# A change to a kernel

A Trainium2 kernel in raw Bass. Each change is traced through the code before it is run; then its result is given, and at the end why.

## The inputs

From the reference program:

~~~python
D_MODEL = 1024
BATCH = 1
SEQ = 256
DEPTH = 2
MOBA_HEAD_DIM = 128
MOBA_HEADS = D_MODEL // (2 * MOBA_HEAD_DIM)
MOBA_BLOCK = 256
MOBA_TOPK = 3
MOBA_QBLOCK = 32
GLA_DV = 128
GLA_HEADS = D_MODEL // (2 * GLA_DV)
GLA_DK = GLA_DV // 2
GLA_GATE_RANK = 16
GLA_GATE_NORM = 16.0
GLA_CHUNK = 64
GDN_DK = 128
GDN_DV = 128
GDN_HEADS = D_MODEL // GDN_DV
GDN_CONV = 4
GDN_CHUNK = 64
RPE_BUCKETS = 32
RPE_MAX_DIST = 2048
N_EXPERTS = 64
TOP_K = 6
N_GROUPS = 8
TOPK_GROUPS = 4
D_EXPERT = 256
D_SHARED = 256
ROUTED_SCALE = 2.5
MOE_BLOCK = 128
DEEPNORM_ALPHA = float((2 * DEPTH) ** 0.25)
DEEPNORM_BETA = float((8 * DEPTH) ** -0.25)
LN_EPS = 1e-5
NORM_EPS = 1e-6
N_EVEN = (DEPTH + 1) // 2
N_ODD = DEPTH // 2
MOBA_W = MOBA_HEADS * MOBA_HEAD_DIM
GLA_QK_W = GLA_HEADS * GLA_DK
GLA_V_W = GLA_HEADS * GLA_DV
EVEN_SPLITS = (MOBA_W, MOBA_W, MOBA_W, GLA_QK_W, GLA_QK_W, GLA_V_W, GLA_V_W, GLA_GATE_RANK)
EVEN_IN = sum(EVEN_SPLITS)
EVEN_MIX = MOBA_W + GLA_V_W
GRID_W = 64
def setup_inputs(seed=0):
    out = dict(first_inputs(seed))
    for name, value in second_inputs(seed + 1).items():
        if name != "x":
            out[name + "_2"] = value
    return out
def setup_inputs(seed=0):
    import zlib
    import numpy as np
    out = dict(_drawn_inputs(seed))
    spreads = {}
    factors = {'rpe_bias': 4.466,
     'ev_gk_w2': 4.68,
     'ev_gk_b': 8.0,
     'ev_norm': 8.0,
     'od_a_log': 3.877,
     'od_dt_bias': 3.18,
     'od_norm': 21.715,
     'ctx_2': 5.701,
     'b_mod_2': 5.454,
     'pool_scale_2': 5.573,
     'q_norm_g_2': 8.0,
     'k_norm_g_2': 8.0,
     'hy_conv_b_2': 8.0,
     'hy_b1_2': 8.0,
     'hy_b2_2': 5.433,
     'hy_freq_2': 8.0}
    for name, (base, spread) in spreads.items():
        noise = np.random.default_rng([zlib.crc32(name.encode()), seed]).standard_normal(out[name].shape)
        drawn = base * np.exp(spread * noise) if base else spread * noise
        out[name] = jnp.asarray(drawn.astype(out[name].dtype))
    for name, factor in factors.items():
        out[name] = (out[name] * factor).astype(out[name].dtype)
    return out
~~~

## The kernel

This version passes the check below. Parts that the changes do not touch are left out, as marked.

~~~python
import math
from contextlib import ExitStack
import numpy as np
import concourse.bass as bass
from concourse import mybir
F32 = mybir.dt.float32
ACT = mybir.ActivationFunctionType
ALU = mybir.AluOpType
AX = mybir.AxisListType
D = 1024
T = 256
NE = 64
ALPHA = float(4 ** 0.25)
FIXED = 4
TURN = "SS" + "QP" * 3 + "P" + "QP" * 6 + "Q"
BLOCKS = []
for kind in TURN:
    at = BLOCKS[-1][0] + BLOCKS[-1][1] if BLOCKS else 0
    BLOCKS.append((at, 4, 32) if kind == "Q" else (at, 2, 64))
# ... lines 20 to 22 left out
def shape_constants():
# ... lines 24 to 33 left out
    key = np.where(np.arange(NE) < FIXED, 1e6 - 1e5 * np.arange(NE), 63.0 - np.arange(NE))
    rank, rows, light = np.zeros(NE), np.zeros(NE), 0
    heavy = FIXED
    for kind, (p0, n, r) in zip(TURN, BLOCKS):
        for x in range(p0, p0 + n):
            rows[x] = r
            rank[x] = x if kind == "S" else 0
    for kind, (p0, n, r) in zip(TURN, BLOCKS):
        for x in range(p0, p0 + n):
# ... lines 43 to 45 left out
    for kind, (p0, n, r) in zip(TURN, BLOCKS):
        for x in range(p0, p0 + n):
            if kind == "Q":
                rank[x], light = light, light + 1
    blk["krow"] = np.broadcast_to(key, (128, NE))
    blk["rank"] = np.broadcast_to(rank, (128, NE))
    blk["rows"] = np.broadcast_to(rows, (128, NE))
    col = np.zeros((128, 2))
    col[0:NE, 0] = key
    col[0:NE, 1] = 128 * np.arange(NE)
# ... lines 56 to 128 left out
    at, cols, lo = {}, 0, 0
    for n in order:
        at[n] = (cols, blk[n].shape[1])
        cols += blk[n].shape[1]
        if n == first[-1]:
            lo = cols
# ... lines 135 to 147 left out
class Ticks:
# ... lines 149 to 160 left out
    def arrive(self, s, *key):
        self.n[s] = self.n.get(s, 0) + 16
        self.ev.table["landed", key] = (self.ev.sem(s), self.n[s])
        return self.ev.sem(s), 16
# ... lines 165 to 180 left out
        before = self.freed.get(b, ())
# ... lines 182 to 193 left out
        before = self.held.get(s)
# ... lines 195 to 198 left out
def build(nc, A, out, at, lo, tab_at):
    ctx = ExitStack()
    with ctx:
# ... lines 202 to 209 left out
        P, C, V, G, Q = (Ticks(ev, n) for n in ("pe", "act", "dve", "pool", "sp"))
        on = ev.at
# ... lines 212 to 230 left out
        order = sb("order", [1, 2, NE], mybir.dt.int32)
# ... lines 232 to 236 left out
        scr = nc.dram_tensor("scr_tab", [4, 512], F32, kind="Internal")
# ... lines 238 to 246 left out
        conv_w, colv, hyf = F("conv"), F("cols"), F("hyf")
# ... lines 248 to 286 left out
        def place(s):
            return wbuf[:, s, :] if s < 6 else (S(7, 2048), S(8, 2048), flat(wP[:, :, :]), S(1, 2048), S(2, 2048), misc,
                                                hma[:, 2, :], hma[:, 0, :], cst[:, lo:lo + 2048],
                                                cst[:, lo + 2048:lo + 4096])[s - 6]
        def unit(key, a, b):
            return place(slots.of.get(key, 0))[:, 0:a * b].rearrange("p (a b) -> p a b", b=b)
        def next_slot(e, key):
            s, before = slots.take(key)
            if before is not None:
                e.wait_ge(*on("used", before))
            return s
        def load(e, key, src):
            s = next_slot(e, key)
            e.dma_start(place(s)[:, 0:src.shape[1]], src).then_inc(*Q.arrive(f"w{s}", key))
# ... lines 301 to 303 left out
        def proj_f(e, key, n, rhs, freed_by, ready=None):
            u = unit(key, 8, n)
            p = fill_bank(e, key, freed_by)
            e.wait_ge(*on("landed", key))
# ... lines 308 to 315 left out
        def proj_t(e, key, n, lhs, freed_by, ready=None):
            u = unit(key, 8, n)
            p = fill_bank(e, key, freed_by)
            e.wait_ge(*on("landed", key))
# ... lines 320 to 329 left out
        def down(e, key, rhs, first, last):
            u = unit(key, 2, 1024)
            e.wait_ge(*on("landed", key))
            for kk in range(2):
                for j in range(8):
                    i = mm(e, Y(j), u[:, kk, j * 128:j * 128 + 128], rhs[kk], first and kk == 0 and j % 2 == 0,
                           last and kk == 1 and j % 2 == 1, True)
# ... lines 337 to 359 left out
        def out_pe(e, kind, src, ready, res, between=None, order=(0, 1, 2, 3)):
            take_y(e, ("y_res", res))
            for i, q in enumerate(order):
                if ready[q] is not None:
                    e.wait_ge(*on(*ready[q]))
                down(e, (kind, q), [src[:, 2 * q, :], src[:, 2 * q + 1, :]], i == 0, i == 3)
                if between is not None:
                    between(i)
        def out_rows_pe(e, kind, src, ready, res, between=None, order=(0, 1, 2, 3)):
            for i, q in enumerate(order):
# ... lines 370 to 374 left out
                for m in range(2):
                    for f in range(2):
                        for kk in range(2):
                            t = mm(e, YT(m, f), src[:, 2 * q + kk, m * 128:m * 128 + 128], u[:, kk, f * 512:f * 512 + 512],
                                   False, i == 3 and kk == 1, True)
# ... lines 380 to 390 left out
        def rows_pe(e, kind, cols, ready=None):
            for f in range(2):
# ... lines 393 to 395 left out
                for k in range(4):
                    j = 4 * f + k
                    t = mm(e, p[:, k * 128:k * 128 + 128], cols[:, j:j + 1].broadcast_to([128, 128]), ident, k == 0, k == 3,
# ... lines 399 to 407 left out
        def scale_dve(e, kind, q, res, rows):
            u = unit((kind, q), 2, 1024)
            e.wait_ge(*on("landed", (kind, q)))
# ... lines 411 to 425 left out
        def ada_steps(e, tasks):
            for n in tasks:
                c, total = TASKS[n][1], acc[:, n % 2, :]
                for k in range(8):
                    q, i = k // 2, k % 2
                    w = ada_at(n, q)[:, i * 1024:i * 1024 + 1024]
                    if i == 0:
                        e.wait_ge(*on("landed", ("ada", n, q)))
# ... lines 434 to 451 left out
        def ada_load(e, n, q, d, wait):
# ... lines 453 to 455 left out
            e.dma_start(ada_at(n, q), A["ada"][TASKS[n][0], q]).then_inc(*G.arrive(f"ada_w{(4 * n + q) % d}", ("ada", n, q)))
# ... lines 457 to 476 left out
        def ada_dve(e, n):
# ... lines 478 to 481 left out
            src, add = bank("ada_col", n)[:, 0:8], modb[:, r, :]
            if n not in WHOLE:
                src = bank("ada_col", n)[:, 256:512].rearrange("p (j t r) -> p j t r", j=2, t=4)[:, :, :, 0]
                dst, add = (x.rearrange("p (t j) -> p j t", j=2) for x in (dst, add))
            e.scalar_tensor_tensor(dst, src, one, add, ALU.add, ALU.add).then_inc(*V.up("mods", n))
# ... lines 487 to 493 left out
        def start_sp(e):
            e.dma_start(tab[:, :], A["table"]).then_inc(*Q.arrive("in_tab", "tab_in"))
            for n in range(2):
                for q in range(4):
                    e.dma_start(ada_at(n, q), A["ada"][n, q]).then_inc(*Q.arrive(f"in_a{4 * n + q}", ("ada", n, q)))
            e.dma_start(flat(xT[:, :, :]), A["xT"]).then_inc(*Q.arrive("in_x", "x"))
        def start_act(e):
            e.wait_ge(*on("landed", "tab_in"))
# ... lines 502 to 508 left out
        def start_dve(e):
# ... lines 510 to 513 left out
            e.wait_ge(*on("landed", "x"))
# ... lines 515 to 526 left out
        def rstd_act(e, kind, src, sq, eps, ready, rs, rs_free, between=None):
            for i in range(4):
                e.wait_ge(*on(*ready(i)))
                afn(e, sq[:, 2 * i:2 * i + 2, :], src[:, 2 * i:2 * i + 2, :], ACT.Square).then_inc(
# ... lines 531 to 583 left out
        def res_dve(e, kind, vi, l, hbase, hsec, f):
# ... lines 585 to 601 left out
            def turned(m):
                e.wait_ge(*on("n_t", kind, m, 0))
                for j in range(4):
                    o, p = slice(m * 128, m * 128 + 128), bank("n_t", kind, m, 0)[:, j * 128:j * 128 + 128]
# ... lines 606 to 676 left out
        def even_sp(e):
            for n, i in enumerate(E_ORDER):
                if n == 2:
                    e.dma_start(cst[:, 0:lo], A["consts"][:, 0:lo]).then_inc(*Q.arrive("in", "in"))
                load(e, ("e_proj", i), A["ev_glr"] if i == 12 else A["ev_in"][i])
            load_out(e, "e_out", A["ev_out"], E_OUT)
        def even_pool(e):
            e.wait_ge(*on("e_tabc"))
            e.dma_start(scr.ap(), rs_t[0:4, 0, :]).then_inc(*G.arrive("tab", "tab"))
            e.wait_ge(*on("landed", "tab"))
            for qt in range(2):
                src = bass.AP(scr, 128 * (1 - qt), [[1, 128], [512, 4], [1, 256]])
                e.dma_start(hank[:, qt, :, :], src).then_inc(*G.arrive("tab", "hank"))
        def even_pe(e):
# ... lines 691 to 694 left out
            def bias_pe():
                p = fill_bank(e, ("e_tab",), ("e_tabc",))
                e.wait_ge(*on("landed", "in"))
                mm(e, p[0:4, :], rpe33, K("hot")[0:33, :], True, True).then_inc(*P.up("e_tab"))
            def scores(h):
                for qt in range(2):
# ... lines 701 to 706 left out
                    if q == 0:
                        e.wait_ge(*on("landed", "hank"))
# ... lines 709 to 827 left out
        def even_act(e):
# ... lines 829 to 850 left out
            e.wait_ge(*on("landed", "in"))
# ... lines 852 to 870 left out
            rows_act(e, "r0", g_rows, (("landed", "tab"),))
# ... lines 872 to 883 left out
        def even_dve(e):
            def proj(i, dst, rows=128, cols=512, tokens=False):
                e.wait_ge(*on("e_proj", i))
                p = bank("e_proj", i)[0:rows, 0:cols]
# ... lines 888 to 1113 left out
        def by_row(v, q):
            p0, n, rows = BLOCKS[q]
            return v[:, :, p0:p0 + n].unsqueeze(3).broadcast_to([128, 2, n, rows])
        def of_block(v, q):
            return v.rearrange("p m (x r) -> p m x r", r=BLOCKS[q][2])
        def chosen_dve(e, l, q):
            p0, n, rows = BLOCKS[q]
            if q > 1:
                e.wait_ge(*on("m_xg", l, q - 2, 1))
            row = K("iota")[:, 0:rows].unsqueeze(1).unsqueeze(1).broadcast_to([128, 2, n, rows])
            e.tensor_tensor(of_block(m_G[q % 2], q), row, by_row(r_rk, q), ALU.is_equal).then_inc(*V.up("m_G", l, q))
        def shares_dve(e, l, q):
            if q > 1:
                e.wait_ge(*on("m_tt", l, q - 2))
            e.wait_ge(*on("m_G", l, q))
            e.tensor_tensor(of_block(m_PW[q % 2], q), of_block(m_G[q % 2], q), by_row(r_w, q), ALU.mult).then_inc(
                *V.up("m_PW", l, q))
        def gather_pe(e, l, q, half):
            p = fill_bank(e, ("m_xg", l, q, half), ("m_xl", l, q, half))
            e.wait_ge(*on("m_G", l, q))
            for kk in range(4):
                k = 4 * half + kk
                for m in range(2):
                    t = mm(e, p[:, kk * 128:kk * 128 + 128], n_tok[:, m, k * 128:k * 128 + 128], m_G[q % 2][:, m, :],
                           m == 0, m == 1)
            t.then_inc(*P.up("m_xg", l, q, half))
        def gather_act(e, l, q):
            e.wait_ge(*on("m_xg", l, q, 0))
            if q == 1:
                e.wait_ge(*on("m_shv", l, 1))
            for k in range(4):
                t = afn(e, m_xl[q % 2][:, k, :], bank("m_xg", l, q, 0)[:, k * 128:k * 128 + 128], ACT.Identity,
                        scale=comb[:, 2, k:k + 1], bias=comb[:, 3, k:k + 1])
            t.then_inc(*C.up("m_xl", l, q, 0))
        def gather_dve(e, l, q):
            e.wait_ge(*on("m_xg", l, q, 1))
            for k in range(4, 8):
                t = ts(e, m_xl[q % 2][:, k, :], bank("m_xg", l, q, 1)[:, (k - 4) * 128:(k - 4) * 128 + 128],
                       comb[:, 2, k:k + 1], comb[:, 3, k:k + 1], ALU.mult, ALU.add)
            t.then_inc(*V.up("m_xl", l, q, 1))
        def scatter_pe(e, l, q, m):
            for f in range(2):
                e.wait_ge(*on("m_ysc", l, q, f))
                t = mm(e, YT(m, f), m_tp[:, q % 2, 256 + m * 128:384 + m * 128], m_ys[:, q % 2, f * 512:f * 512 + 512],
                       False, q == NB - 1, True)
                if q == NB - 1:
                    t.then_inc(*P.up("y_out", f"m{l}", m, f))
            if m and q < NB - 1:
                t.then_inc(*P.up("m_y", l, q))
            elif m:
                P.also("m_y", l, q)
        def moe_sp(e, l, own, opening):
            out_of = [slots.ids[(slots.i + i) % NS] for i in range(NS)]
            opening = [(out_of[s[1]] if isinstance(s, tuple) else s, x) for s, x in opening]
            begin = [s for s, _ in own] + [s for s, _ in opening]
            cycle = [s for s, _ in own] + [13] + [s for s, _ in opening]
            slots.ids, slots.i = begin + cycle * 14, 0
            opens = dict([*own, *opening, (13, ("m_sh", l, 1, 1))])
            for s, x in opens.items():
                if x is not None:
                    slots.held.pop(s, None)
            def fill(key, src):
                s = next_slot(e, key)
                x = opens.pop(s, None)
                if x is not None:
                    e.wait_ge(*on(*x))
                e.dma_start(place(s)[:, 0:src.shape[1]], src).then_inc(*Q.arrive(f"w{s}", key))
            fill(("m_rt", l), A["router"][l])
            fill(("m_shg", l), A["sh_gu"][l, 0])
            fill(("m_shu", l), A["sh_gu"][l, 1])
            for q, (p0, n, rows) in enumerate(BLOCKS):
                if 0 <= q - SHARED_AT < 8:
                    j = q - SHARED_AT
                    if j > 1:
                        e.wait_ge(*on("m_shy", l, j - 2))
                    e.dma_start(flat(m_shd[j % 2]), A["sh_d"][l, j]).then_inc(*Q.arrive(f"shd{j % 2}", ("m_shd", l, j)))
                if p0 == FIXED:
                    e.wait_ge(*on("m_ord", l))
                rows_of = [bass.ds(0 if ev.dry else v, 128) for v in
                           ([128 * x for x in range(p0, p0 + n)] if p0 < FIXED else
                            [e.value_load(order[0:1, l, x:x + 1], min_val=0, max_val=128 * (NE - 1))
                             for x in range(p0, p0 + n)])]
# ... lines 1196 to 1202 stand in the diff
            p = fill_bank(e, ("m_cnt", l), ("m_key", l))
            e.wait_ge(*on("m_msk", l))
            for m in range(2):
                mm(e, p[0:64, 0:64], ones[:, 0:64], r_msk[:, m, :], m == 0, m == 1)
            for m in range(2):
                t = mm(e, p[0:64, 64:65], r_msk[:, m, :], ones[:, 0:1], m == 0, m == 1)
            t.then_inc(*P.up("m_cnt", l))
            p = fill_bank(e, ("m_rank", l), ("m_rT", l))
            mm(e, p[0:64, 0:128], r_msk[:, 0, :], K("before"), True, True)
            mm(e, p[0:64, 128:256], r_msk[:, 0, :], ones, True, False)
            mm(e, p[0:64, 128:256], r_msk[:, 1, :], K("before"), False, True)
            for m in range(2):
                t = tr(e, p[0:64, 256 + m * 128:384 + m * 128], r_msk[:, m, :])
            t.then_inc(*P.up("m_rank", l))
        def weights_pe(e, l):
            p = fill_bank(e, ("m_selt", l), ("m_sT", l))
            e.wait_ge(*on("m_selr", l))
            for m in range(2):
                t = tr(e, p[0:64, m * 128:m * 128 + 128], r_sel[:, m, :])
            t.then_inc(*P.up("m_selt", l))
        def order_pe(e, l):
            p = fill_bank(e, ("m_perm", l), ("m_tab", l))
            e.wait_ge(*on("m_pi", l))
            e.wait_ge(*on("m_rT", l))
            e.wait_ge(*on("m_sT", l))
            for m in range(2):
                mm(e, p[:, m * 64:m * 64 + 64], r_rT[:, m * 128:m * 128 + 128], r_pi, True, True)
            for m in range(2):
                mm(e, p[:, 128 + m * 64:192 + m * 64], r_sT[:, m * 128:m * 128 + 128], r_pi, True, True)
            mm(e, p[0:1, 256:320], K("kcol")[0:64, 1:2], r_pi, True, True).then_inc(*P.up("m_perm", l))
        def shared_pe(e, l, j):
            e.wait_ge(*on("m_shv", l, 1))
            e.wait_ge(*on("m_shs2", l, j))
            for m in range(2):
                for kk in range(2):
                    t = mm(e, YT(m, j // 4)[:, (j % 4) * 128:(j % 4) * 128 + 128], m_shh[:, kk, m * 128:m * 128 + 128],
                           m_shd[j % 2][:, kk, :], False, False, True)
            t.then_inc(*P.up("m_shy", l, j))
        def moe_pe(e, l, h):
            p = fill_bank(e, ("m_log", l), ("m_exp", l))
            u = unit(("m_rt", l), 8, 64)
            e.wait_ge(*on("landed", ("m_rt", l)))
            for m in range(2):
                for k in range(8):
                    if k % 4 == 0:
                        e.wait_ge(*on("n_h", h, m, k // 4))
                    t = mm(e, p[:, m * 64:m * 64 + 64], hT[:, k, m * 128:(m + 1) * 128], u[:, k, :], k == 0, k == 7)
            t.then_inc(*P.up("m_log", l))
            P.also("used", ("m_rt", l))
            def shared(m, half):
                key = (("m_shg", l), ("m_shu", l))[half]
                u = unit(key, 8, 256)
                e.wait_ge(*on("landed", key))
                for k in range(8):
                    t = mm(e, bank("m_sh", l, m)[:, half * 256:half * 256 + 256], u[:, k, m * 128:m * 128 + 128],
                           hT[:, k, :], k == 0, k == 7)
                t.then_inc(*P.up("m_sh", l, m, half))
                if m == 1:
                    P.also("used", key)
            fill_bank(e, ("m_sh", l, 0), ("m_shv", l, 0))
            shared(0, 0)
            shared(0, 1)
            ranks_pe(e, l)
            fill_bank(e, ("m_sh", l, 1), ("m_shv", l, 1))
            shared(1, 0)
            weights_pe(e, l)
            order_pe(e, l)
            shared(1, 1)
            take_yt(e, f"m{l}")
            for m in range(2):
                for f in range(2):
                    e.wait_ge(*on("n_x", h, m, f))
            gather_pe(e, l, 0, 0)
            add_x_pe(e)
            gather_pe(e, l, 0, 1)
            for q, (p0, n, rows) in enumerate(BLOCKS):
                es = range(p0, p0 + n)
                at = [slice(rows * i, rows * i + rows) for i in range(n)]
                p = fill_bank(e, ("m_gu", l, q), ("m_hh", l, q))
                e.wait_ge(*on("m_xl", l, q, 0))
                for k in range(8):
                    k0 = k // 4 * 4
                    if k == 4:
                        e.wait_ge(*on("m_xl", l, q, 1))
                    for i, x in enumerate(es):
                        u = unit(("m_w", l, x, k0), 4, 512)
                        if k == k0:
                            e.wait_ge(*on("landed", ("m_w", l, x, k0)))
                        t = mm(e, p[at[i], :], m_xl[q % 2][:, k, at[i]], u[:, k - k0, :], k == 0, k == 7, True)
                        if k % 4 == 3:
                            t.then_inc(*P.up("m_gu", l, q, k0, i))
                            P.also("used", ("m_w", l, x, k0))
                P.also("m_gu", l, q, 1)
                if q:
                    scatter_pe(e, l, q - 1, 0)
                if q + 1 < NB:
                    gather_pe(e, l, q + 1, 0)
                if q == 1:
                    p = fill_bank(e, ("m_topt", l), ("m_topr", l))
                    e.wait_ge(*on("m_top", l))
                    tr(e, p[0:1, 0:128], rt8[:, 0, 2, 0:1]).then_inc(*P.up("m_topt", l))
                if 0 <= q - SHARED_AT < 8:
                    shared_pe(e, l, q - SHARED_AT)
                p = fill_bank(e, ("m_tt", l, q), ("m_ttc", l, q))
                e.wait_ge(*on("m_PW", l, q))
                for m in range(2):
                    tr(e, p[:, 256 + m * 128:384 + m * 128], m_PW[q % 2][:, m, :])
                e.wait_ge(*on("m_hh", l, q))
                for i in range(2):
                    t = tr(e, p[:, i * 128:i * 128 + 128], m_hh[:, q % 2, i * 128:i * 128 + 128])
                t.then_inc(*P.up("m_tt", l, q))
                if q:
                    scatter_pe(e, l, q - 1, 1)
                if q + 1 < NB:
                    gather_pe(e, l, q + 1, 1)
                for half in range(2):
                    p = fill_bank(e, ("m_ys", l, q, half), ("m_ysc", l, q, half))
                    e.wait_ge(*on("m_ttc", l, q))
                    for kk in range(2):
                        for i, x in enumerate(es):
# ... lines 1323 to 1328 stand in the diff
                            if kk == 1:
                                t.then_inc(*P.up("m_ys", l, q, half, i))
                                if half == 1:
                                    P.also("used", key)
                    P.also("m_ys", l, q, half)
            for m in range(2):
                scatter_pe(e, l, NB - 1, m)
            over(e, l, over_pe, P)
        def moe_act(e, l):
            e.wait_ge(*on("m_log", l))
            afn(e, r_sc, pair(bank("m_log", l)[:, 0:128]), ACT.Exp, scale=-1.0).then_inc(*C.up("m_exp", l))
            for m in range(2):
                if m:
                    e.wait_ge(*on("m_rank", l))
                    afn(e, r_mT, bank("m_rank", l)[0:64, 256:512], ACT.Copy).then_inc(*C.up("m_mT", l))
                    e.wait_ge(*on("m_selt", l))
                    afn(e, r_sT, bank("m_selt", l)[0:64, 0:256], ACT.Copy).then_inc(*C.up("m_sT", l))
                e.wait_ge(*on("m_sh", l, m, 1))
                afn(e, m_sh[:, m, :], bank("m_sh", l, m)[:, 0:256], ACT.Silu).then_inc(*C.up("m_shs", l, m))
            gather_act(e, l, 0)
            for q in range(NB):
                e.wait_ge(*on("m_gu", l, q, 1))
                if q > 1:
                    e.wait_ge(*on("m_hh", l, q - 2))
                afn(e, m_sg[:, q % 2, :], bank("m_gu", l, q)[:, 0:256], ACT.Silu).then_inc(*C.up("m_sg", l, q))
                if q + 1 < NB:
                    gather_act(e, l, q + 1)
            over(e, l, over_act, C)
            e.preload_act_table_set(LN_EXP)
        def moe_dve(e, l):
            router_dve(e, l)
            def shared(m):
                e.wait_ge(*on("m_shs", l, m))
                e.tensor_tensor(m_shh[:, m, :], bank("m_sh", l, m)[:, 256:512], m_sh[:, m, :], ALU.mult).then_inc(
                    *V.up("m_shv", l, m))
            shared(0)
            order_dve(e, l)
            tables_dve(e, l)
            shares_dve(e, l, 0)
            chosen_dve(e, l, 1)
            shared(1)
            gather_dve(e, l, 0)
            past_dve(e, l)
            for q in range(NB):
                if 0 <= q - SHARED_AT < 8:
                    j = q - SHARED_AT
                    x = m_shd[j % 2]
                    e.wait_ge(*on("landed", ("m_shd", l, j)))
                    e.tensor_tensor(x, x, bc(g_rows[j // 4][:, (j % 4) * 128:(j % 4) * 128 + 128], 2), ALU.mult).then_inc(
                        *V.up("m_shs2", l, j))
                e.wait_ge(*on("m_sg", l, q))
                if q > 1:
                    e.wait_ge(*on("m_tt", l, q - 2))
                e.tensor_tensor(m_hh[:, q % 2, :], bank("m_gu", l, q)[:, 256:512], m_sg[:, q % 2, :],
                                ALU.mult).then_inc(*V.up("m_hh", l, q))
                if q == 1:
                    over_ranks_dve(e, l)
                if q + 2 < NB:
                    chosen_dve(e, l, q + 2)
                if q + 1 < NB:
                    shares_dve(e, l, q + 1)
                e.wait_ge(*on("m_tt", l, q))
                if q > 1:
                    e.wait_ge(*on("m_y", l, q - 2))
                e.tensor_copy(m_tp[:, q % 2, :], bank("m_tt", l, q)[:, :]).then_inc(*V.up("m_ttc", l, q))
                if q + 1 < NB:
                    gather_dve(e, l, q + 1)
                for f in range(2):
                    if q == 0:
                        e.wait_ge(*on("g_rowc", f"m{l}", f))
                    e.wait_ge(*on("m_ys", l, q, f))
                    e.tensor_tensor(m_ys[:, q % 2, f * 512:f * 512 + 512], bank("m_ys", l, q, f)[:, :], g_rows[f],
                                    ALU.mult).then_inc(*V.up("m_ysc", l, q, f))
            over(e, l, over_dve, V)
        o_wT = S(3, 2048)[0:64, 0:256]
        o_hid = S(0, 8, 256).rearrange("p (h m) n -> p h m n", m=2)
        o_hsg = S(1, 2, 256)
        o_wv = S(1, 8, 256)[:, 4:6, :]
        def over(e, l, body, who):
            L = f"m{l}"
# ... lines 1409 to 1412 left out
            with e.If_ne(flag, 0):
# ... lines 1414 to 1417 left out
                e.wait_ge(*on(L + "o_y", NE - 1))
                e.wait_ge(*on(L + "o_h", NE - 1, 1))
                e.wait_ge(*on(L + "o_w", NE - 1))
# ... lines 1421 to 1423 left out
        def over_sp(e, L, l):
            for x in range(NE):
                row = e.value_load(order[0:1, l, x:x + 1], min_val=0, max_val=128 * (NE - 1))
                if x > 1:
                    e.wait_ge(*on(L + "o_y", x - 2))
                for w in range(3):
                    src = A["moe_d"][l] if w == 2 else A["moe_gu"][l, w]
                    e.dma_start(wbuf[:, (x % 2) * 3 + w, :], src[bass.ds(0 if ev.dry else row, 128), :]).then_inc(*Q.arrive(f"{L}o_w{x % 2}", (L, "over", x)))
        def over_pe(e, L, l):
# ... lines 1433 to 1446 left out
            for x in range(NE + 1):
                if x < NE:
# ... lines 1449 to 1452 left out
                    e.wait_ge(*on("landed", (L, "over", x)))
                    for m in range(2):
# ... lines 1455 to 1457 left out
                        for half in range(2):
                            for k in range(8):
                                u = over_unit(x, k // 4)[:, k % 4, half * 256 + m * 128:half * 256 + m * 128 + 128]
                                t = mm(e, ps[n % 3][:, half * 256:half * 256 + 256], u, hT[:, k, :], k == 0, k == 7)
                        t.then_inc(*P.up(L + "o_g", x, m))
                if x:
# ... lines 1464 to 1466 left out
                    for kk in range(2):
                        for m in range(2):
                            for f in range(2):
                                t = mm(e, YT(m, f), o_hid[:, (x - 1) % 4, kk, m * 128:m * 128 + 128],
                                       u[:, kk, f * 512:f * 512 + 512], False, False, True)
                    t.then_inc(*P.up(L + "o_y", x - 1))
        def over_act(e, L, l):
            for x in range(NE):
# ... lines 1475 to 1484 left out
        def over_dve(e, L, l):
# ... lines 1486 to 1495 left out
            for x in range(NE):
                e.wait_ge(*on("landed", (L, "over", x)))
# ... lines 1498 to 1959 left out
        def rms_dve(e, kind, src, base, gi, dst, ready, mcols=None, u=None):
# ... lines 1961 to 1967 left out
            for i in range(4):
                o = u[:, 2 * i:2 * i + 2, :]
                e.wait_ge(*on(*ready(i)))
                e.tensor_tensor(o, src[:, 2 * i:2 * i + 2, :], bc(rs, 2), ALU.mult).then_inc(*V.up("n_n", kind, i))
# ... lines 1972 to 1986 left out
        def attn_sp(e):
# ... lines 1988 to 1990 left out
            e.dma_start(flat(a_cT), A["ctxT"]).then_inc(*Q.arrive("cx", "ctx"))
# ... lines 1992 to 1994 left out
        def attn_pool(e):
            e.wait_ge(*on("m_ys", 1, NB - 1, 1))
            e.dma_start(cst[:, lo:], A["consts"][:, lo:]).then_inc(*G.arrive("c2", "late"))
            e.wait_ge(*on("n_n", "m1", 0, 0))
            ada_pool(e, A_ADA[0:1])
            e.dma_start(y_w3, A["hy_w3_2"]).then_inc(*G.arrive("hw3", "w3"))
# ... lines 2001 to 2003 left out
        def attn_pe(e):
            rstd_pe(e, "ax", S(7, 8, 256))
            rstd_pe(e, "ac", S(6, 8, 256))
            def both(key, o):
                u, src = unit(key, 8, 256), (a_hc, hT)[o]
                p = fill_bank(e, key + (o,), (key[0] + "c", o))
                e.wait_ge(*on("landed", key))
                if o == 0:
                    e.wait_ge(*on("n_h", "ac", 7))
                for m in range(2):
                    for k in range(8):
                        a1, a2 = (u[:, k, m * 128:m * 128 + 128], src[:, k, :]) if key[0] == "a_k" else \
                            (src[:, k, m * 128:m * 128 + 128], u[:, k, :])
# ... lines 2017 to 2067 left out
            e.wait_ge(*on("landed", "late"))
# ... lines 2069 to 2121 left out
        def attn_act(e):
            rstd_act(e, "ax", xT, S(7, 8, 256), eps6, lambda i: ("n_x", "m1", 1, i // 2), rs_t[:, 0, 0:256], None)
            rstd_act(e, "ac", a_cT, S(6, 8, 256), eps6, lambda i: ("landed", "ctx"), rs_t[:, 1, 0:256], None)
# ... lines 2125 to 2186 left out
        def attn_dve(e):
            rms_dve(e, "ax", xT, 12, 8, hT, lambda i: ("n_x", "m1", 1, i // 2))
            rms_dve(e, "ac", a_cT, 12, 8, a_hc, lambda i: ("landed", "ctx"), modc, a_cT)
# ... lines 2190 to 2366 left out
        def hyena_sp(e):
# ... lines 2368 to 2371 left out
            for i in range(4):
                e.wait_ge(*on("o_u", i // 2, i % 2))
                e.dma_start(out[:, 512 * i:512 * i + 512], o_tok[:, i // 2, (i % 2) * 512:(i % 2) * 512 + 512]).then_inc(
                    *Q.arrive("out", "out", i))
            e.wait_ge(*on("landed", "out", 3))
# ... lines 2377 to 2383 left out
        def filt_pe(e, n):
            m, q, o, hf = Y_FILT[n]
            p = fill_bank(e, ("y_filt", n), ("y_fd", n))
            if n == 0:
                e.wait_ge(*on("y_hd", 1))
                e.wait_ge(*on("landed", "w3"))
# ... lines 2390 to 2405 left out
        def spectrum_dve(e, n):
            q, c = Y_SPEC[n]
            o = slice(c * 512, c * 512 + 512)
# ... lines 2409 to 2417 left out
        def hyena_pe(e):
# ... lines 2419 to 2448 left out
            def rows_and_weights():
# ... lines 2450 to 2457 left out
                e.wait_ge(*on("landed", ("y_fn",)))
# ... lines 2459 to 2655 left out
        def pool_program(e):
            start_pool(e)
            e.wait_ge(*on("landed", ("ada", 1, 3)))
# ... lines 2659 to 2726 left out
def small_table(v):
# ... lines 2728 to 2743 left out
    cols, n = [], 0
    for name, a in (("hcw", v["hy_conv_w_2"][0]), ("hcb", v["hy_conv_b_2"][0]), ("skip", v["hy_skip_2"][0]),
# ... lines 2746 to 2748 left out
        cols.append(by_column(a))
        n += cols[-1].shape[1]
    put("cols", np.concatenate(cols, 1))
# ... lines 2752 to 2815 left out
~~~

## The check

Each version is built for the chip and then run in the instruction-level simulator with its race detector on. The run must end, and the outputs must be finite and agree with the reference within bounds. A version can fail by a data race, a semaphore race, a deadlock, NaN or inf, wrong values, a read of memory that it has not written, or a refusal by the build. The simulator fills memory that was never written with NaN and refuses most reads of bytes that still belong to an earlier tile. The race detector takes semaphore waits and drains, with what follows from them, as order. Queue order serves between TensorE's matmuls and transposes, except in the row-tile case below; on another engine it does not order a compute instruction's write after an earlier compute instruction's read, whatever the distance. It also counts as data races, when nothing orders them, two engines on one PSUM bank and 32-partition quadrant, reads included; two matmuls from different row tiles of one tiling mode into one bank and quadrant; and two Pool instructions in which different Q7 cores both read or both write the same 16 partitions, the cores being counted from each operand's start partition. A wait on an engine's compute instruction covers its earlier compute instructions. Most reads of SBUF or PSUM bytes last written under another tensor's name are refused, padding included.

## Change 1, to the kernel above

~~~diff
--- before.py
+++ after.py
@@ -1196,7 +1196,16 @@
                 for part in (0, 4, "d"):
                     for x in range(n):
                         src = A["moe_d"][l] if part == "d" else A["moe_gu"][l, part // 4]
-                        fill(("m_w", l, p0 + x, part), src[rows_of[x], :])
+                        key = ("m_w", l, p0 + x, part)
+                        if part == "d" and p0 + x == NE - 1:
+                            s = next_slot(e, key)
+                            for f in range(2):
+                                cols = slice(f * 512, f * 512 + 512)
+                                e.dma_start(place(s).rearrange("p (k n) -> p k n", k=2)[:, :, cols],
+                                            src[rows_of[x], :].rearrange("p (k n) -> p k n", k=2)[:, :, cols]).then_inc(
+                                                *(Q.arrive(f"w{s}", key) if f else Q.arrive("w_half", (*key, 0))))
+                        else:
+                            fill(key, src[rows_of[x], :])
             slots.ids, slots.i = list(range(NS)), 0
             over(e, l, over_sp, Q)
         def ranks_pe(e, l):
@@ -1323,6 +1332,8 @@
                             key = ("m_w", l, x, "d")
                             u = unit(key, 2, 1024)
                             if half == 0 and kk == 0:
+                                e.wait_ge(*on("landed", (*key, 0) if x == NE - 1 else key))
+                            if half == 1 and kk == 0 and x == NE - 1:
                                 e.wait_ge(*on("landed", key))
                             t = mm(e, p[at[i], :], m_tp[:, q % 2, kk * 128 + rows * i:kk * 128 + rows * i + rows],
                                    u[:, kk, half * 512:half * 512 + 512], kk == 0, kk == 1, True)
~~~

### Trace

1. The hunks, in order.
 - Hunk 1, `moe_sp`, inner fill loop. Every weight tile still goes through `fill`, except part `"d"` of expert `NE - 1` = 63. That tile takes its slot with `next_slot` and is loaded by two DMAs, each over 128 partitions, k = 2 and 512 columns. The f = 0 DMA raises a new semaphore `w_half` under key `(*key, 0)`. The f = 1 DMA raises `w{s}` under `key`.
 - Hunk 2, `moe_pe`, down projection. At `half == 0 and kk == 0` the wait for expert 63 moves to `(*key, 0)`. At `half == 1 and kk == 0` a wait on `key` is added for expert 63. No PSUM bank, shape or tensor changes.

2. Which trips take the new branch? `TURN` is SS, three QP, P, six QP, Q, which is 2 + 6 + 1 + 12 + 1 = 22 blocks. Expert counts are 4, then 18 (total 22), then 2 (24), then 36 (60), then 4 (64). The last block has p0 = 60, n = 4, rows = 32, so expert 63 is x = 3 in `moe_sp` and i = 3 in `moe_pe`. In block 0 (experts 0 and 1) or a middle Q block, `p0 + x == NE - 1` and `x == NE - 1` are both false, and the old fill and old wait remain. Inside `moe_sp` x is the offset and inside `moe_pe` x is the expert number; each condition uses its own form correctly. Each layer therefore makes one split load.

3. Do the DMA columns match what PE reads? `unit(key, 2, 1024)` maps element (kk, c) to column kk * 1024 + c. Half 0 reads columns 0 to 511 and 1024 to 1535. Half 1 reads 512 to 1023 and 1536 to 2047. The source row is 2048 wide, as the `unit` map and the old full-row fill imply, so `"p (k n) -> p k n", k=2` gives n = 1024. The f = 0 slice is columns 0:512 of both k, and f = 1 is 512:1024 of both k. The source side matches.

4. Does the destination side give n = 1024 as well? Here `place(s)` is rearranged whole, while `fill` first cut it with `[:, 0:src.shape[1]]`. A place wider than 2048 would put k = 1 in the wrong column. `wbuf`, `S(.., 2048)` and the two `cst` places are used as 2048 wide. The widths of `misc`, `wP` and `hma` are left out.
 The slot can be partly located. `moe_sp` makes 3 + 3 * 64 = 195 takes, and the split take is the last, index 194. If own, opening and 13 cover the 16 places once, `begin` has 15 entries and the take falls at 179 in the cycle, 179 mod 16 = 3. That is the fourth entry of `own + [13] + opening`. The caller's `own` is left out, so no printed line shows a wide place there. This remains a residual risk and not a finding.

5. Is skipping the `opens` part of `fill` safe? `opens.pop(s, None)` matters only for the first take of a slot in this layer. Before index 194 the cycle has gone round more than ten times, so every slot, 13 included, has been popped by an earlier `fill`. The new branch would have popped nothing, which closes the question.

6. Is the slot free before either DMA writes it? `next_slot` runs once, before the f loop, and does `e.wait_ge(*on("used", before))` for the previous holder. Both DMAs are issued by SP after that wait, so both follow it. They write disjoint columns and need no order between themselves. `slots.take(key)` receives the same key as before, so `unit(key, ...)` on PE still finds the slot.

7. Does each PE read follow its own DMA? The Trainium skill's DMA page says that two DMAs of one queue are not ordered in completion, and that only the full increment of 16 shows that the data has landed. So here the f = 1 semaphore is not used to stand for f = 0.
 - Half 0, kk = 0, i = 3: wait on `landed (*key, 0)`, which is `w_half` at 16 in the first layer. The matmul reads columns 0:512. At kk = 1 it reads 1024:1536, written by the same DMA and covered by the same wait.
 - Half 1, kk = 0, i = 3: wait on `landed key`, the value of `w{s}` reached by f = 1. Then columns 512:1024 are read, and 1536:2048 at kk = 1.
 The loop order is half, kk, i, so neither wait comes later than its first read. Experts 60 to 62 wait at half 0 on the full key. The race question closes for both halves.

8. Do the key lookups agree? `arrive(self, s, *key)` stores `"landed", key` with key a one-element tuple. The stored key is `(("m_w", l, 63, "d", 0),)`, and PE asks `on("landed", ("m_w", l, 63, "d", 0))`, the form used by the other `m_w` landed keys. In `(*key, 0) if x == NE - 1 else key` the conditional sits inside the argument, so other experts get the plain key. The five-element tuple clashes with no four-element weight key, and layer l keeps the two layers apart. The call evaluates only one of the two `Q.arrive` branches per f, so no count is raised without a DMA.

9. Can different increments meet a wait? `w{s}` gets 16 from f = 1 only, exactly as one fill gave, so the later counts of that slot are unchanged. Its previous fill was waited by PE before `used`, and SP waited on that.
 `w_half` is shared by layers 0 and 1 at values 16 and 32. Order after the layer 0 wait is enough for the layer 1 increment. SP in layer 1 waits `on("m_ord", l)` at p0 = 4, long before block 21. The expert order comes from the masks through `m_cnt`, and in program order PE's layer 1 `ranks_pe` is behind its layer 0 wait on `w_half`. The slot wait on `used` for a layer 1 weight also descends from PE in layer 1. The first DMA has also been waited to 16 by then, so at most one DMA is in flight on this semaphore.

10. Does the next user of the place know that both halves are finished? `P.also("used", key)` is recorded at half 1, kk = 1, on a PE instruction behind both waits. `over_sp` rewrites `wbuf`, with its opening waits partly left out. The waits that PE passes before its last matmuls cover both DMAs, so any order formed from PE's completion remains sufficient. `attn_pool` rewrites `cst[:, lo:]` after `on("m_ys", 1, NB - 1, 1)`. That signal is on half 1 of block 21, after the f = 0 and f = 1 waits alike. Nothing downstream loses an order.

11. Can the new waits deadlock? SP issues f = 0 and f = 1 back to back with no wait between them, after the slot wait that the old fill also had. PE's half 0 wait needs f = 0 and its half 1 wait needs f = 1. Neither DMA needs anything from PE's last down projection, so no cycle forms.

12. Are the operands legal? Each side is 128 partitions by 2 by 512. Partitions stay in dim 0, and the later dims step inside the row, as the Trainium skill requires of SBUF-side DMA patterns. The last dim is contiguous. There are 256 data runs over 16 engines, far below 65,535 each. The source carries the register row offset of `bass.ds`, already used by three DMAs per expert, and the split touches free columns only. Queue SP, dtype and memories are as in `fill`. One semaphore is added; the existing total is left out.

13. Weighing. No race, count error or cycle follows from the printed lines. The riskiest access is PE's half 0 read of columns 1024:1536, which would be uncovered if neither `key` nor `(*key, 0)` were awaited. It is closed by `e.wait_ge(*on("landed", (*key, 0) if x == NE - 1 else key))`. What remains is the uncut width of `place(s)` at one slot, which would misplace k = 1, and the unseen semaphore total. The forecast is that the version passes.

Verdict before the run: it passes the check (chance of passing: 87 in 100).

### Result

The version passed the check.

## Why change 1 passed

A near version failed with a semaphore race:

~~~text
SemaphoreRace: PE (I-16240) waits for semaphore $126 w13 >= 192, which can be met by SP (I-1517) (incremented it to 192) and also by SP (I-1522) (incremented it to 208): on hardware the wait may pass after either.
~~~

From that version to this one:

~~~diff
--- before.py
+++ after.py
@@ -1204,5 +1204,5 @@
                                 e.dma_start(place(s).rearrange("p (k n) -> p k n", k=2)[:, :, cols],
                                             src[rows_of[x], :].rearrange("p (k n) -> p k n", k=2)[:, :, cols]).then_inc(
-                                                *Q.arrive(f"w{s}", (*key, f) if f == 0 else key))
+                                                *(Q.arrive(f"w{s}", key) if f else Q.arrive("w_half", (*key, 0))))
                         else:
                             fill(key, src[rows_of[x], :])
~~~

The most fragile place is the completion count of the two half loads. SP issues both back to back after one `next_slot`, with no wait between them, and PE waits for the first half alone.

In the near version both halves raised one semaphore through `Q.arrive(f"w{s}", (*key, f) if f == 0 else key)`. The message matches this: PE (I-16240) waits for w13 >= 192, which SP I-1517 (to 192) or SP I-1522 (to 208) can meet. These are likely f = 0 and f = 1, since their counts are 16 apart and only the first is awaited at 192.

The deciding rule is in the message and on the Trainium skill's DMA page: two DMAs in flight on one semaphore can fill each other's count, because each engine posts its own increment and nothing orders the DMAs across engines.

`*(Q.arrive(f"w{s}", key) if f else Q.arrive("w_half", (*key, 0)))` gives f = 0 its own semaphore. Each count then has one DMA in flight: `w_half` is used once per layer, and `w{s}` rises by 16 for this tile. The waits sit before the first reads, `(*key, 0)` before half 0 and `key` before half 1, and the column halves match those reads.

On a chip. No chip run of this version is shown, and a pass in the simulator leaves that open.

The trace in hindsight. The forecast was right. Step 9 decided it: `w{s}` "gets 16 from f = 1 only", and at most one DMA is in flight on `w_half`; step 7 supplied the coverage of both halves. The 22 blocks, 195 takes, 179 mod 16 = 3 and 256 runs recount correctly. Step 13 ranked an uncovered half 0 read as riskiest, while the near run failed on a shared count. Step 4 left the slot's width open. The near run names w13, whose place is `hma[:, 0, :]`, and the pass settles the width for the simulated run, as it does the semaphore total in step 12. Steps 4, 10 and 12 leaned on left-out lines, as they said; step 9's ordering through `m_ord` also runs through left-out DVE code.

To carry over. When one DMA is split in two so that a consumer can start on the first part, check that the two parts, if in flight together, raise different semaphores, and that each read waits for the full count of the part it reads.
